# A change to a kernel

A Trainium2 kernel in Tile. Each change is traced through the code before it is run; then its result is given, and at the end why.

## The inputs

From the reference program:

~~~python
D_MODEL = 2048
BATCH = 1
SEQ = 512
DEPTH = 1
RMS_EPS = 1e-6
PLE_DIM = 256
SSD_HEAD_DIM = 64
SSD_INNER = D_MODEL
SSD_HEADS = SSD_INNER // SSD_HEAD_DIM
SSD_GROUPS = 4
SSD_STATE = 128
SSD_BC = SSD_GROUPS * SSD_STATE
SSD_CHUNK = 256
CONV_K = 4
CONV_CH = SSD_INNER + 2 * SSD_BC
POOL_WINDOWS = (2, 4, 8, 16)
POOL_WIDTH = D_MODEL
POOL_GROUPS = len(POOL_WINDOWS)
POOL_GROUP_W = POOL_WIDTH // POOL_GROUPS
ATTN_PATTERNS = ((128, 1), (512, 4), (2048, 16))
ATTN_HEAD_DIM = 128
ATTN_HEADS_PER_GROUP = 4
ATTN_HEADS = ATTN_HEADS_PER_GROUP * len(ATTN_PATTERNS)
ATTN_QKV_W = ATTN_HEADS * ATTN_HEAD_DIM
ATTN_OUT = ATTN_HEADS_PER_GROUP * ATTN_HEAD_DIM
ATTN_BLOCK = 128
N_BRANCHES = 3
IN_SIZES = (SSD_INNER, CONV_CH, SSD_HEADS,
            POOL_WIDTH, POOL_WIDTH,
            ATTN_QKV_W, ATTN_QKV_W, ATTN_QKV_W,
            ATTN_OUT,
            N_BRANCHES * D_MODEL)
N_IN = sum(IN_SIZES)
IN_SPLITS = tuple(int(s) for s in np.cumsum(IN_SIZES)[:-1])
~~~

The reference program's inputs, by name, type and shape:

~~~text
x: float32 [1, 512, 2048]
p: float32 [1, 1, 512, 256]
norm_g: float32 [1, 2048]
w_in: float32 [1, 2048, 20512]
conv_w: float32 [1, 4, 3072]
conv_b: float32 [1, 3072]
dt_bias: float32 [1, 32]
a_log: float32 [1, 32]
d_skip: float32 [1, 32]
ssd_norm_g: float32 [1, 2048]
w_br_ssd: float32 [1, 2048, 2048]
pool_w: float32 [1, 4, 512, 512]
pool_scale: float32 [1, 2048]
w_br_pool: float32 [1, 2048, 2048]
q_norm_g: float32 [1, 128]
k_norm_g: float32 [1, 128]
w_br_attn: float32 [1, 512, 2048]
w_out: float32 [1, 2048, 2048]
ple_norm_g: float32 [1, 2048]
w_ple_gate: float32 [1, 2048, 2048]
w_ple_proj: float32 [1, 256, 2048]
~~~

## The kernel

This version passes the check below.

~~~python
from collections import deque
from contextlib import ExitStack
import concourse.bass as bass
import concourse.tile as tile
from concourse import mybir
from concourse.masks import make_identity
from concourse._compat import with_exitstack
F32 = mybir.dt.float32
F32R = mybir.dt.float32r
AF = mybir.ActivationFunctionType
ALU = mybir.AluOpType
AX = mybir.AxisListType
PSUM = bass.MemoryType.PSUM
DRAM = bass.MemoryType.DRAM
L = 512
D = 2048
NT = 54
EPS = 1e-6
NEG = -3e38
SCALE = 128.0 ** -0.5
Z_SSD, XBC, BM, CM, DT = 0, 2048, 4096, 4608, 5120
U_POOL, Z_POOL, QO, KO, VO, Z_ATT, GATES = 5152, 7200, 9248, 10784, 12320, 13856, 14368
WINDOWS = (2, 4, 8, 16)
DIL = (1, 4, 4)
@with_exitstack
def hybrid_kernel(ctx: ExitStack, tc: tile.TileContext, x, p, norm_g, w_in, conv_w, conv_b, dt_bias, a_log,
                  d_skip, ssd_norm_g, w_br_ssd, pool_w, pool_scale, w_br_pool, q_norm_g, k_norm_g, w_br_attn,
                  w_out, ple_norm_g, w_ple_gate, w_ple_proj, out):
    nc = tc.nc
    V, A, G, PE = nc.vector, nc.scalar, nc.gpsimd, nc.tensor
    x, out = x[0], out[0]
    p, w_in, conv_w = p[0, 0], w_in[0], conv_w[0]
    w_br_ssd, pool_w, w_br_pool, w_br_attn = w_br_ssd[0], pool_w[0], w_br_pool[0], w_br_attn[0]
    w_out, w_ple_gate, w_ple_proj = w_out[0], w_ple_gate[0], w_ple_proj[0]
    const = ctx.enter_context(tc.tile_pool(name="const", bufs=1))
    big = ctx.enter_context(tc.tile_pool(name="big", bufs=2))
    tp = ctx.enter_context(tc.tile_pool(name="tp", bufs=NT))
    wp = ctx.enter_context(tc.tile_pool(name="wp", bufs=3))
    psum = ctx.enter_context(tc.tile_pool(name="psum", bufs=3, space=PSUM))
    dram = ctx.enter_context(tc.tile_pool(name="dram", bufs=1, space=DRAM))
    ctx.enter_context(tc.manual_schedule())
    def T(name="t", dtype=F32):
        return tp.tile([128, L], dtype, name=name, tag="t")
    def PS():
        return psum.tile([128, L], F32, name="ps", tag="s", bufs=3)
    def PG():
        return psum.tile([128, L], F32, name="pg", tag="g", bufs=5)
    def rows(t):
        return slice(t * 128, (t + 1) * 128)
    tasks, other = deque(), deque()
    now = {"t": 0}
    def step(q):
        while q:
            try:
                next(q[0])
                return
            except StopIteration:
                q.popleft()
    def tick():
        now["t"] += 1
        step(tasks)
        step(other)
    def flush():
        while tasks or other:
            tick()
    def fresh(t0, n):
        while now["t"] < t0 + n:
            yield
    plan, raws, parts = [], {}, {}
    state = {"dma": 0, "split": 0}
    EARLY = 6
    def load(n):
        while state["dma"] <= n and state["dma"] < len(plan):
            src, k, c = plan[state["dma"]]
            t = wp.tile([128, k, c], F32, name="raw", tag="raw", bufs=2)
            nc.sync.dma_start(out=t, in_=src.rearrange("(k p) c -> p k c", p=128))
            raws[state["dma"]] = t
            state["dma"] += 1
    def split(n):
        while state["split"] <= n and state["split"] < len(plan):
            i = state["split"]
            load(i)
            r = raws.pop(i)
            _, k, c = plan[i]
            if c == 32:
                hl = wp.tile([128, k, 2 * c], F32R, name="hi", tag="hi")
                A.copy(hl[:, :, 0:c], r)
                V.tensor_sub(hl[:, :, c:], r, hl[:, :, 0:c].bitcast(F32))
                parts[i] = hl
            else:
                hi = wp.tile([128, k, c], F32R, name="hi", tag="hi")
                lo = wp.tile([128, k, c], F32R, name="lo", tag="lo")
                A.copy(hi, r)
                (G if 1 < i < EARLY else V).tensor_tensor(lo, r, hi.bitcast(F32), op=ALU.subtract)
                parts[i] = (hi, lo)
            state["split"] += 1
            load(i + 2)
    jobs = []
    def product(ps, lh, ll, rh, rl, first, last):
        PE.matmul(ps, lhsT=lh, rhs=rh, start=first, stop=False)
        PE.matmul(ps, lhsT=lh, rhs=rl, start=False, stop=False)
        PE.matmul(ps, lhsT=ll, rhs=rh, start=False, stop=last)
    def job_a(w, c0, kn, xk, evac, pre=None, post=None):
        es = []
        for e in range(kn // 2):
            plan.append((w[e * 256:(e + 1) * 256, c0:c0 + L], 2, L))
            es.append(len(plan) - 1)
        def run():
            ps = {}
            for e, idx in enumerate(es):
                split(idx + (1 if idx < 4 else 2))
                hi, lo = parts.pop(idx)
                for t in range(4):
                    if e == 0:
                        ps[t] = PG()
                    for k in range(2):
                        kt = 2 * e + k
                        xh, xl = xk(kt, t)
                        product(ps[t], xh, xl, hi[:, k], lo[:, k], kt == 0, kt == kn - 1)
                if e == len(es) - 1:
                    for t in range(4):
                        evac(t, ps[t])
                    if post:
                        post()
                tick()
        jobs.append((pre, run))
    def job_b(w, c0, kn, xk, evac, pre=None, post=None, tiles=2):
        es = []
        for e in range(kn // 4):
            plan.append((w[e * 512:(e + 1) * 512, c0:c0 + tiles * 128], 4, tiles * 128))
            es.append(len(plan) - 1)
        def run():
            ps = {}
            for e, idx in enumerate(es):
                split(idx + 2)
                hi, lo = parts.pop(idx)
                for n in range(tiles):
                    if e == 0:
                        ps[n] = PG()
                    for k in range(4):
                        kt = 4 * e + k
                        xh, xl = xk(kt)
                        product(ps[n], hi[:, k, rows(n)], lo[:, k, rows(n)], xh, xl, kt == 0, kt == kn - 1)
                if e == len(es) - 1:
                    for n in range(tiles):
                        evac(n, ps[n])
                    if post:
                        post()
                tick()
        jobs.append((pre, run))
    def hook(f):
        jobs.append((f, lambda: None))
    ident = const.tile([128, 128], F32, name="ident")
    make_identity(nc, ident)
    cols = const.tile([128, 188], F32, name="cols")
    SG, PSC, PLG, CB, QK, CW, DSK = 0, 16, 32, 48, 72, 76, 172
    small = const.tile([128, 160], F32, name="small")
    small_at = {"n": 0}
    def sm(n):
        a = small_at["n"]
        small_at["n"] += n
        assert small_at["n"] <= 160
        return small[:, a:a + n]
    ss16, rt16 = sm(16), sm(16)
    ss16b, rt16b = sm(16), sm(16)
    scr16, scr16b = sm(16), sm(16)
    def rsqrt(dst, src, tmp, inv_n):
        V.tensor_scalar(src, src, inv_n, EPS, op0=ALU.mult, op1=ALU.add)
        A.activation(tmp, src, AF.Sqrt)
        V.reciprocal(dst, tmp)
        V.tensor_mul(tmp, dst, dst)
        V.tensor_mul(tmp, tmp, src)
        V.tensor_scalar(tmp, tmp, -0.5, 1.5, op0=ALU.mult, op1=ALU.add)
        V.tensor_mul(dst, dst, tmp)
    def split_to(hi, lo, src):
        A.copy(hi, src)
        V.tensor_sub(lo, src, hi.bitcast(F32))
    def split_scaled(hi, lo, ps, col):
        A.activation(hi, ps, AF.Identity, scale=col)
        V.scalar_tensor_tensor(lo, ps, col, hi.bitcast(F32), op0=ALU.mult, op1=ALU.subtract)
    def row_bcast(ap1, n, off=0):
        return bass.AP(tensor=ap1.tensor, offset=ap1.offset + off, ap=[[0, 128], [1, n]])
    ple_d = dram.tile([L, D], F32, name="ple_d")
    pT = {}
    def load_p():
        pt = []
        for i in range(2):
            t = T("p")
            nc.sync.dma_start(out=t.rearrange("q (t c) -> q t c", t=2),
                              in_=p[i * 256:(i + 1) * 256, :].rearrange("(t q) c -> q t c", q=128))
            pt.append(t)
        return pt
    xt = [[T("x") for _ in range(4)] for _ in range(4)]
    def load_xt(t):
        for j in range(4):
            nc.sync.dma_start(out=xt[t][j], in_=x[rows(t), j * L:(j + 1) * L])
    def load_columns():
        va, vb = T("va"), T("vb")
        V.memset(va[0:80, 0:128], 0.0)
        for o, ap, n in ((SG, ssd_norm_g, 16), (PSC, pool_scale, 16), (PLG, ple_norm_g, 16), (CB, conv_b, 24),
                         (QK, q_norm_g, 1), (QK + 1, k_norm_g, 1)):
            G.dma_start(out=va[o:o + n, 0:128], in_=ap[0].rearrange("(r c) -> r c", c=128))
        G.dma_start(out=vb[0:96, 0:128], in_=conv_w.rearrange("k (r c) -> (k r) c", c=128))
        for i in range(2):
            G.dma_start(out=cols[64 * i:64 * i + 64, DSK:DSK + 16],
                        in_=bass.AP(tensor=d_skip.tensor, offset=d_skip.offset + i, ap=[[0, 64], [2, 16]]))
        yield
        yield
        ps = PS()
        PE.transpose(ps[:, 0:76], va[0:76, 0:128], ident[0:76, 0:76])
        PE.transpose(ps[:, 128:224], vb[0:96, 0:128], ident[0:96, 0:96])
        V.tensor_copy(cols[:, 0:76], ps[:, 0:76])
        V.tensor_copy(cols[:, CW:CW + 96], ps[:, 128:224])
        V.tensor_mul(cols[:, QK + 2:QK + 3], cols[:, QK:QK + 1], cols[:, QK + 1:QK + 2])
    def col(o):
        return cols[:, o:o + 1]
    Hh = big.tile([128, 16, L], F32R, name="hh", tag="H")
    Hl = big.tile([128, 16, L], F32R, name="hl", tag="H")
    HT = [Hh, Hl]
    gb = []
    def warm(n):
        ps = PG()
        for _ in range(n):
            PE.matmul(ps[:, 0:128], lhsT=ident, rhs=ident, start=True, stop=True)
    def start():
        grow = T("grow")
        nc.sync.dma_start(out=grow[0:4], in_=norm_g.rearrange("o (r c) -> (o r) c", c=L))
        pt = load_p()
        load(0)
        load_xt(0)
        load(1)
        load_xt(1)
        load_xt(2)
        A.activation(scr16[:, 0:1], ident[:, 0:1], AF.Sqrt)
        def g_rows(j):
            ps = PG()
            PE.matmul(ps, lhsT=ident[0:4, j:j + 1].to_broadcast([4, 128]), rhs=grow[0:4], start=True, stop=True)
            gb.append(T("gb"))
            A.copy(gb[j], ps)
        warm(4)
        for kt in range(2):
            ps = PS()
            for t in range(4):
                c = (t % 2) * 256 + kt * 128
                PE.transpose(ps[:, rows(t)], pt[t // 2][:, c:c + 128], ident)
            pT[kt] = T("ph", F32R), T("pl", F32R)
            split_to(*pT[kt], ps)
        split(0)
        g_rows(0)
        g_rows(1)
        for j in range(2, 4):
            gb.append(T("gb"))
            G.dma_start(out=gb[j], in_=row_bcast(norm_g, L, j * L))
        load_xt(3)
    def x_sq(t):
        for j in range(4):
            sq = T("sq")
            A.activation(sq, xt[t][j], AF.Square, accum_out=ss16[:, 4 * t + j:4 * t + j + 1])
    def x_scale(t):
        V.tensor_reduce(rt16b[:, t:t + 1], ss16[:, 4 * t:4 * t + 4], axis=AX.X, op=ALU.add)
        rsqrt(rt16[:, t:t + 1], rt16b[:, t:t + 1], scr16[:, t:t + 1], 1.0 / D)
        for j in range(4):
            if j >= 2:
                G.tensor_scalar(xt[t][j], xt[t][j], rt16[:, t:t + 1], 1.0, op0=ALU.mult, op1=ALU.mult)
                G.tensor_tensor(xt[t][j], xt[t][j], gb[j], op=ALU.mult)
            else:
                V.scalar_tensor_tensor(xt[t][j], xt[t][j], rt16[:, t:t + 1], gb[j], op0=ALU.mult, op1=ALU.mult)
    def x_turn(t):
        for j in range(4):
            ps = PS()
            for k in range(4):
                PE.transpose(ps[:, rows(k)], xt[t][j][:, rows(k)], ident)
            pv = ps.rearrange("q (k c) -> q k c", k=4)
            hv, lv = Hh[:, 4 * j:4 * j + 4, rows(t)], Hl[:, 4 * j:4 * j + 4, rows(t)]
            A.copy(hv, pv)
            V.tensor_sub(lv, pv, hv.bitcast(F32))
    def x_norm():
        split(2)
        x_scale(1)
        x_sq(2)
        yield
        x_turn(0)
        split(3)
        x_scale(2)
        x_sq(3)
        yield
        x_turn(1)
        split(4)
        x_scale(3)
        yield
        x_turn(2)
        x_turn(3)
    def hk(kt):
        return HT[0][:, kt], HT[1][:, kt]
    def hkt(kt, t):
        return HT[0][:, kt, rows(t)], HT[1][:, kt, rows(t)]
    def ple_evac(j):
        def f(t, ps):
            o = T("ple")
            if t % 4:
                V.tensor_copy(o, ps)
            else:
                A.copy(o, ps)
            nc.sync.dma_start(out=ple_d[rows(t), j * L:(j + 1) * L], in_=o)
        return f
    hook(start)
    hook(lambda: (x_sq(0), split(1), x_scale(0), x_sq(1)))
    hook(lambda: tasks.append(x_norm()))
    for j in range(4):
        job_a(w_ple_proj, j * L, 2, lambda kt, t: (pT[kt][0][:, rows(t)], pT[kt][1][:, rows(t)]), ple_evac(j))
    hook(flush)
    hook(lambda: tasks.append(load_columns()))
    qT, kT, vv, oo, stat = {}, {}, {}, {}, {}
    masks = {}
    def make_masks():
        m = T("mask")
        masks["t"] = m
        G.memset(m, 0.0)
        G.affine_select(out=m[:, 0:128], in_=m[:, 0:128], compare_op=ALU.is_ge, fill=NEG, base=0,
                        pattern=[[1, 128]], channel_multiplier=-1)
        G.affine_select(out=m[:, 128:256], in_=m[:, 128:256], compare_op=ALU.is_ge, fill=NEG, base=0,
                        pattern=[[-1, 128]], channel_multiplier=1)
        G.affine_select(out=m[:, 256:384], in_=m[:, 256:384], compare_op=ALU.is_ge, fill=NEG, base=0,
                        pattern=[[-1, 128]], channel_multiplier=1)
        v = m[:, 384:388]
        V.tensor_reduce(v, ident.rearrange("q (a c) -> q c a", c=4), axis=AX.X, op=ALU.max)
        V.tensor_scalar(v, v, -NEG, NEG, op0=ALU.mult, op1=ALU.add)
        mv = m[:, 256:384].rearrange("q (a c) -> q a c", c=4)
        V.tensor_tensor(mv, mv, v[:, None, :].to_broadcast([128, 32, 4]), op=ALU.min)
    def qk_evac(raw, ss):
        def f(t, ps):
            q, sq = T("q"), T("sq")
            A.copy(q, ps)
            G.tensor_tensor(sq, q, q, op=ALU.mult)
            V.tensor_reduce(ss[:, 4 * t:4 * t + 4], sq.rearrange("q (h d) -> q h d", h=4), axis=AX.X, op=ALU.add)
            raw[t] = q
        return f
    def qk_norm(gi, raw, ss, rt, tmp, dst, is_k):
        rsqrt(rt, ss, tmp, 1.0 / 128)
        for t in range(4):
            qv = raw[t].rearrange("q (h d) -> q h d", h=4)
            V.tensor_mul(qv, qv, rt[:, 4 * t:4 * t + 4][:, :, None].to_broadcast([128, 4, 128]))
        yield
        yield
        r = DIL[gi]
        for h in range(4):
            ps = PS()
            for t in range(4):
                PE.transpose(ps[:, rows(t)], raw[t][:, rows(h)], ident)
            o = T("kT" if is_k else "qT")
            ov, iv = o, ps
            if r > 1:
                ov = o.rearrange("q (r i) -> q i r", r=r)
                iv = ps.rearrange("q (i r) -> q i r", r=r)
            if is_k:
                A.activation(ov, iv, AF.Identity, scale=col(QK + 2))
            else:
                A.copy(ov, iv)
            dst[gi, h] = o
            if h % 2 == 1:
                yield
    def attn_core(gi, t0):
        yield from fresh(t0, 2)
        nm, den = stat[gi]
        r = DIL[gi]
        for h in range(4):
            oo[gi, h] = T("o")
        for b in range(4):
            wide = gi == 0 and b > 0
            kw = 256 if wide else 128
            nh = L // kw
            k0 = (b - 1) * 128 if wide else b * 128
            if gi == 2:
                mask = masks["t"][:, 256:384]
            elif wide:
                mask = masks["t"][:, 0:256]
            else:
                mask = masks["t"][:, 128:256]
            es = []
            mx = sm_mx[:, 0:4]
            for z in range(4 // nh):
                ps = PS()
                for hh in range(nh):
                    h = z * nh + hh
                    PE.matmul(ps[:, hh * kw:(hh + 1) * kw], lhsT=qT[gi, h][:, rows(b)],
                              rhs=kT[gi, h][:, k0:k0 + kw], start=True, stop=True)
                e = T("e")
                ev = e.rearrange("q (h k) -> q h k", h=nh)
                V.tensor_add(ev, ps.rearrange("q (h k) -> q h k", h=nh),
                             mask[:, None, :].to_broadcast([128, nh, kw]))
                V.tensor_reduce(mx[:, z * nh:(z + 1) * nh], ev, axis=AX.X, op=ALU.max)
                es.append(e)
            V.tensor_scalar(nm[:, 4 * b:4 * b + 4], mx, -SCALE, None, op0=ALU.mult)
            for z in range(4 // nh):
                for hh in range(nh):
                    c = 4 * b + z * nh + hh
                    ev = es[z][:, hh * kw:(hh + 1) * kw]
                    A.activation(ev, ev, AF.Exp, bias=nm[:, c:c + 1], scale=SCALE, accum_out=den[:, c:c + 1])
            yield
            ets = []
            for z in range(4 // nh):
                ps = PS()
                for i in range(4):
                    PE.transpose(ps[:, rows(i)], es[z][:, rows(i)], ident)
                et = T("et")
                if z == 0:
                    A.copy(et, ps)
                else:
                    V.tensor_copy(et, ps)
                ets.append(et)
            yield
            ps = PS()
            for h in range(4):
                z, hh = divmod(h, nh)
                nk = kw // 128
                for kb in range(nk):
                    PE.matmul(ps[:, rows(h)], lhsT=vv[gi, k0 // 128 + kb][:, rows(h)],
                              rhs=ets[z][:, rows(hh * nk + kb)], start=kb == 0, stop=kb == nk - 1)
            for h in range(4):
                if gi == 0:
                    ov, iv = oo[gi, h][:, rows(b)], ps[:, rows(h)]
                else:
                    ov, iv = oo[gi, h].rearrange("q (i r) -> q r i", r=4)[:, b], ps[:, rows(h)]
                if h % 2:
                    V.tensor_copy(ov, iv)
                else:
                    A.copy(ov, iv)
            yield
        if gi == 2:
            other.append(combine())
    sm_mx = sm(4)
    for gi in range(3):
        stat[gi] = (sm(16), sm(16)) if gi == 0 else None
    st_more = const.tile([128, 64], F32, name="st_more")
    stat[1] = (st_more[:, 0:16], st_more[:, 16:32])
    stat[2] = (st_more[:, 32:48], st_more[:, 48:64])
    hook(make_masks)
    def v_perm(gi):
        def f(kt, t):
            if gi == 0:
                return hkt(kt, t)
            return tuple(HT[i][:, kt].rearrange("q (i r) -> q r i", r=4)[:, t] for i in range(2))
        return f
    def v_evac(gi):
        def f(t, ps):
            v = T("v")
            if t % 2:
                V.tensor_copy(v, ps)
            else:
                A.copy(v, ps)
            vv[gi, t] = v
        return f
    def attention(gi):
        rq, rk = {}, {}
        job_a(w_in, QO + gi * L, 16, hkt, qk_evac(rq, ss16),
              post=lambda: tasks.append(qk_norm(gi, rq, ss16, rt16, scr16, qT, False)))
        job_a(w_in, KO + gi * L, 16, hkt, qk_evac(rk, ss16b),
              post=lambda: tasks.append(qk_norm(gi, rk, ss16b, rt16b, scr16b, kT, True)))
        job_a(w_in, VO + gi * L, 16, v_perm(gi), v_evac(gi), post=lambda: tasks.append(attn_core(gi, now["t"])))
    for gi in range(3):
        attention(gi)
    zs_att, Ya = {}, {}
    def za_evac(j):
        def f(n, ps):
            z = T("za")
            A.activation(z, ps, AF.Silu)
            zs_att[2 * j + n] = z
        return f
    w_d = dram.tile([12, L], F32, name="w_d")
    def combine():
        rw = {}
        for gi in range(3):
            r = DIL[gi]
            for s in range(2):
                ps = PS()
                for b in range(4):
                    PE.transpose(ps[0:4, rows(b)], stat[gi][s][:, 4 * b:4 * b + 4], ident)
                o = T("st")
                ov, iv = o[0:4], ps[0:4]
                if r > 1:
                    ov = ov.rearrange("q (i r) -> q r i", r=r)
                    iv = iv.rearrange("q (r i) -> q r i", r=r)
                A.copy(ov, iv)
                rw[gi, s] = o
            yield
        m = T("mn")
        V.tensor_tensor(m[0:4], rw[0, 0][0:4], rw[1, 0][0:4], op=ALU.min)
        V.tensor_tensor(m[0:4], m[0:4], rw[2, 0][0:4], op=ALU.min)
        for gi in range(3):
            V.tensor_sub(rw[gi, 0][0:4], m[0:4], rw[gi, 0][0:4])
            A.activation(rw[gi, 0][0:4], rw[gi, 0][0:4], AF.Exp)
            G.tensor_tensor(rw[gi, 1][0:4], rw[gi, 0][0:4], rw[gi, 1][0:4], op=ALU.mult)
        yield
        z = rw[0, 1]
        V.tensor_add(z[0:4], z[0:4], rw[1, 1][0:4])
        V.tensor_add(z[0:4], z[0:4], rw[2, 1][0:4])
        for i in range(4):
            V.reciprocal(z[0:4, rows(i)], z[0:4, rows(i)])
            yield
        for gi in range(3):
            V.tensor_mul(rw[gi, 0][0:4], rw[gi, 0][0:4], z[0:4])
            G.dma_start(out=w_d[4 * gi:4 * gi + 4, :], in_=rw[gi, 0][0:4])
        yield
        yield
        for h in range(4):
            for gi in range(3):
                wb = T("wb")
                nc.sync.dma_start(out=wb, in_=row_bcast(w_d, L, (4 * gi + h) * L))
                rw[gi, h, "b"] = wb
            yield
            for gi in range(3):
                (V if gi == 0 else G).tensor_tensor(oo[gi, h], oo[gi, h], rw[gi, h, "b"], op=ALU.mult)
            yield
            o = oo[0, h]
            V.tensor_add(o, o, oo[1, h])
            V.tensor_add(o, o, oo[2, h])
            V.tensor_mul(o, o, zs_att[h])
            Ya[h] = o
    for j in range(2):
        job_b(w_in, Z_ATT + j * 256, 16, hk, za_evac(j))
    conv = {}
    def conv_evac(ct0):
        def f(n, ps):
            ct = ct0 + n
            a = T("cv")
            A.activation(a, ps, AF.Identity, bias=col(CB + ct), scale=col(CW + 72 + ct))
            for s in range(1, 4):
                V.scalar_tensor_tensor(a[:, s:], ps[:, :L - s], col(CW + (3 - s) * 24 + ct), a[:, s:],
                                       op0=ALU.mult, op1=ALU.add)
            A.activation(a, a, AF.Silu)
            conv[ct] = a
        return f
    dts = {}
    acT_d = dram.tile([128, 128], F32, name="acT_d")
    eaT_d = dram.tile([128, 128], F32, name="eaT_d")
    def dt_prep():
        d0 = T("dt0")
        dts["bias"], dts["a"] = d0[:, 0:32], d0[:, 32:64]
        dts["d0"] = d0
        for o, ap in ((0, dt_bias), (32, a_log)):
            nc.sync.dma_start(out=d0[:, o:o + 32], in_=row_bcast(ap, 32))
        A.activation(dts["a"], dts["a"], AF.Exp)
        c = T("tri")
        dts["c"] = c
        G.memset(c, 1.0)
        G.affine_select(out=c[:, 0:128], in_=c[:, 0:128], compare_op=ALU.is_ge, fill=0.0, base=0,
                        pattern=[[1, 128]], channel_multiplier=-1)
        dts["tri"], dts["one"] = c[:, 0:128], c[:, 128:256]
    hook(dt_prep)
    def dt_evac(ps):
        o = T("dtf")
        A.copy(o[0:64], ps[0:64])
        other.append(dt_task(o))
    def dt_task(o):
        d1, d2 = T("dt1"), T("dt2")
        d0 = dts["d0"]
        dt, da, acum, ea = (d1[:, rows(i)] for i in range(4))
        dec, etot, t1, t2 = (d2[:, rows(i)] for i in range(4))
        t3, t4 = d0[:, rows(1)], d0[:, rows(2)]
        dts.update(dt=dt, acum=acum, ea=ea, dec=dec, etot=etot)
        yield
        yield
        ps = PS()
        for c in range(4):
            PE.transpose(ps[:, c * 64:c * 64 + 64], o[0:64, rows(c)], ident[0:64, 0:64])
        cv = lambda a: a.rearrange("q (c h) -> q c h", c=4)
        bc = lambda a: a[:, None, :].to_broadcast([128, 4, 32])
        pv = ps[:, 0:256].rearrange("q (c s h) -> q c s h", c=4, s=2)
        V.tensor_tensor(cv(t1), pv[:, :, 0], bc(dts["bias"]), op=ALU.add)
        V.tensor_tensor(cv(t1), pv[:, :, 1], cv(t1), op=ALU.add)
        V.scalar_tensor_tensor(t2, t1, -1.0, t1, op0=ALU.mult, op1=ALU.max)
        A.activation(t2, t2, AF.Exp, scale=-1.0)
        yield
        V.tensor_scalar(t3, t2, 2.0, None, op0=ALU.add)
        V.reciprocal(t4, t3)
        V.tensor_mul(t2, t2, t4)
        V.tensor_mul(t3, t2, t2)
        yield
        V.tensor_scalar(t4, t3, 1.0 / 17, None, op0=ALU.mult)
        for k in (15, 13, 11, 9, 7, 5, 3):
            V.scalar_tensor_tensor(t4, t4, 1.0 / k, t3, op0=ALU.add, op1=ALU.mult)
        yield
        V.scalar_tensor_tensor(t4, t4, 1.0, t2, op0=ALU.add, op1=ALU.mult)
        V.tensor_scalar(t1, t1, 0.0, None, op0=ALU.max)
        V.scalar_tensor_tensor(dt, t4, 2.0, t1, op0=ALU.mult, op1=ALU.add)
        V.scalar_tensor_tensor(cv(da), cv(dt), -1.0, bc(dts["a"]), op0=ALU.mult, op1=ALU.mult)
        yield
        yield
        ps = PS()
        PE.matmul(ps[:, 0:128], lhsT=dts["tri"], rhs=da, start=True, stop=True)
        PE.matmul(ps[:, 128:256], lhsT=dts["one"], rhs=da, start=True, stop=True)
        V.tensor_copy(acum, ps[:, 0:128])
        A.activation(ea, ps[:, 0:128], AF.Exp)
        A.activation(etot, ps[:, 128:256], AF.Exp)
        V.tensor_sub(dec, ps[:, 128:256], acum)
        A.activation(dec, dec, AF.Exp)
        yield
        yield
        ps = PS()
        PE.transpose(ps[:, 0:128], acum, ident)
        PE.transpose(ps[:, 128:256], ea, ident)
        V.tensor_copy(t1, ps[:, 0:128])
        V.tensor_copy(t2, ps[:, 128:256])
        G.dma_start(out=acT_d[:, :], in_=t1)
        G.dma_start(out=eaT_d[:, :], in_=t2)
    btok, cbm = {}, {}
    def ssd_prep(t0):
        yield from fresh(t0, 2)
        for j in range(4):
            bt, ct = conv[16 + j], conv[20 + j]
            ps = PS()
            for c in range(4):
                PE.transpose(ps[:, rows(c)], bt[:, rows(c)], ident)
            btok[j] = T("btok")
            A.copy(btok[j], ps)
            ps = PS()
            for c in range(4):
                PE.matmul(ps[:, rows(c)], lhsT=bt[:, rows(c)], rhs=ct[:, rows(c)], start=True, stop=True)
            cbm[j] = T("cbm")
            V.tensor_mul(cbm[j].rearrange("q (c l) -> q c l", c=4), ps.rearrange("q (c l) -> q c l", c=4),
                         dts["tri"][:, None, :].to_broadcast([128, 4, 128]))
            yield
    bcs, bc_at = {}, {"n": 0}
    def load_bc(n):
        while bc_at["n"] <= min(n, 15):
            j, c = divmod(bc_at["n"], 4)
            b = [T("bc"), T("bc")]
            r = c * 32 + 8 * j
            for i in range(2):
                nc.sync.dma_start(out=b[i], in_=row_bcast(acT_d, L, (r + 4 * i) * 128))
            if c > 0:
                e = T("eb")
                for i in range(2):
                    nc.sync.dma_start(out=e[64 * i:64 * i + 64].rearrange("q (r l) -> q r l", r=4),
                                      in_=bass.AP(tensor=eaT_d.tensor, offset=eaT_d.offset + (r + i) * 128,
                                                  ap=[[0, 64], [256, 4], [1, 128]]))
                b.append(e)
            bcs[bc_at["n"]] = b
            bc_at["n"] += 1
    def ssd_core(j, t0):
        S = None
        hv = lambda a: a.rearrange("q (h d) -> q h d", h=8)
        def hb(name, c):
            return dts[name][:, c * 32 + 8 * j:c * 32 + 8 * j + 8][:, :, None].to_broadcast([128, 8, 64])
        st = {}
        def front(c):
            load_bc(4 * j + c + 2)
            bc = bcs.pop(4 * j + c)
            ps = PS()
            for k in range(4):
                PE.transpose(ps[:, rows(k)], conv[4 * j + k][:, rows(c)], ident)
            xtok, xdt, xdec = T("xtok"), T("xdt"), None
            A.copy(xtok, ps)
            G.tensor_tensor(hv(xdt), hv(xtok), hb("dt", c), op=ALU.mult)
            if c < 3:
                xdec = T("xdec")
                G.tensor_tensor(hv(xdec), hv(xdt), hb("dec", c), op=ALU.mult)
            for i in range(2):
                for h in range(4):
                    n = c * 32 + 8 * j + 4 * i + h
                    V.tensor_scalar(bc[i][:, rows(h)], bc[i][:, rows(h)], dts["acum"][:, n:n + 1], 0.0,
                                    op0=ALU.subtract, op1=ALU.min)
                A.activation(bc[i], bc[i], AF.Exp)
            st[c] = (bc, xdt, xdec)
        load_bc(4 * j)
        yield from fresh(t0, 2)
        front(0)
        yield
        for c in range(4):
            if c < 3:
                front(c + 1)
                yield
            bc, xdt, xdec = st.pop(c)
            for i in range(2):
                bv = bc[i].rearrange("q (h l) -> q h l", h=4)
                V.tensor_mul(bv, bv, cbm[j][:, rows(c)][:, None, :].to_broadcast([128, 4, 128]))
            if c > 0:
                po = PS()
                for k in range(4):
                    PE.matmul(po[:, rows(k)], lhsT=S[:, rows(k)], rhs=conv[20 + j][:, rows(c)],
                              start=True, stop=True)
                y = bc[2]
                V.tensor_mul(y, po, y)
            if c < 3:
                pst = PS()
                PE.matmul(pst, lhsT=btok[j][:, rows(c)], rhs=xdec, start=True, stop=True)
                if c == 0:
                    S = T("S")
                    V.tensor_copy(S, pst)
                else:
                    V.tensor_mul(hv(S), hv(S), hb("etot", c))
                    V.tensor_add(S, S, pst)
            yield
            pd = PS()
            for h in range(8):
                q = slice(64 * (h % 2), 64 * (h % 2) + 64)
                PE.matmul(pd[q, rows(h // 2)], lhsT=xdt[:, h * 64:h * 64 + 64], rhs=bc[h // 4][:, rows(h % 4)],
                          start=True, stop=True)
            if c > 0:
                V.tensor_add(y, y, pd)
            else:
                y = pd
            for k in range(4):
                o = conv[4 * j + k][:, rows(c)]
                V.scalar_tensor_tensor(o, o, col(DSK + 4 * j + k), y[:, rows(k)], op0=ALU.mult, op1=ALU.add)
            ssd_done[j] = c
            yield
    ssd_done = {}
    dt_job_entry = len(plan)
    plan.append((w_in[:, DT:DT + 32], 16, 32))
    def dt_run():
        split(dt_job_entry + 2)
        hl = parts.pop(dt_job_entry)
        ps = PG()
        for kt in range(16):
            xh, xl = hk(kt)
            PE.matmul(ps[0:64], lhsT=hl[:, kt], rhs=xh, start=kt == 0, stop=False)
            PE.matmul(ps[0:64], lhsT=hl[:, kt], rhs=xl, start=False, stop=kt == 15)
        dt_evac(ps)
        tick()
    jobs.append((None, dt_run))
    for ct in range(16, 24, 2):
        job_b(w_in, XBC + ct * 128, 16, hk, conv_evac(ct),
              post=(lambda: tasks.append(ssd_prep(now["t"]))) if ct == 22 else None)
    for j in range(4):
        for i in range(2):
            ct = 4 * j + 2 * i
            job_b(w_in, XBC + ct * 128, 16, hk, conv_evac(ct),
                  post=(lambda j=j: tasks.append(ssd_core(j, now["t"]))) if i else None)
    Y, Yh, Yl, sq_sum = conv, {}, {}, {}
    def z_evac(kt0):
        def f(n, ps):
            kt = kt0 + n
            assert ssd_done[kt // 4] == 3
            z = T("zs")
            A.activation(z, ps, AF.Silu)
            y = Y[kt]
            V.tensor_mul(y, y, z)
            A.activation(z, y, AF.Square)
            if kt == 0:
                sq_sum["t"] = z
            else:
                G.tensor_tensor(sq_sum["t"], sq_sum["t"], z, op=ALU.add)
        return f
    for kt in range(0, 16, 2):
        job_b(w_in, Z_SSD + kt * 128, 16, hk, z_evac(kt))
    def y_norm():
        yield
        s, r, v = sq_sum["t"], T("r"), T("v")
        ps = PS()
        PE.matmul(ps, lhsT=dts["one"], rhs=s, start=True, stop=True)
        V.tensor_scalar(v, ps, 1.0 / D, EPS, op0=ALU.mult, op1=ALU.add)
        A.activation(s, v, AF.Sqrt)
        for i in range(4):
            V.reciprocal(r[:, rows(i)], s[:, rows(i)])
        V.tensor_mul(s, r, r)
        V.tensor_mul(s, s, v)
        V.tensor_scalar(s, s, -0.5, 1.5, op0=ALU.mult, op1=ALU.add)
        V.tensor_mul(r, r, s)
        yield
        for k0 in range(0, 16, 3):
            ks = range(k0, min(k0 + 3, 16))
            for kt in ks:
                V.scalar_tensor_tensor(Y[kt], Y[kt], col(SG + kt), r, op0=ALU.mult, op1=ALU.mult)
            for kt in ks:
                Yh[kt], Yl[kt] = T("yh", F32R), T("yl", F32R)
                A.copy(Yh[kt], Y[kt])
                (V if kt % 3 == 0 else G).tensor_tensor(Yl[kt], Y[kt], Yh[kt].bitcast(F32), op=ALU.subtract)
            yield
    hook(lambda: tasks.append(y_norm()))
    m, gs, done = {}, {}, {i: 0 for i in range(16)}
    def gate_job(br, f):
        def ev(n, ps):
            g = T("g")
            A.activation(g, ps, AF.Sigmoid)
            gs[2 * f + n] = g
        job_b(w_in, GATES + br * D + f * 256, 16, hk, ev)
    def br_job(w, kn, xk, f, first, pre=None):
        def ev(n, ps):
            i = 2 * f + n
            done[i] += 1
            g = gs.pop(i)
            V.tensor_mul(g, g, ps)
            if first:
                m[i] = g
            else:
                G.tensor_tensor(m[i], m[i], g, op=ALU.add)
        job_b(w, f * 256, kn, xk, ev, pre=pre)
    def merge(br, w, kn, xk, first, pre=None, after_gates=None):
        gate_job(br, 0)
        for f in range(8):
            if f < 7:
                gate_job(br, f + 1)
            if f == 6 and after_gates:
                hook(after_gates)
            br_job(w, kn, xk, f, first, pre=pre if f == 0 else None)
    merge(0, w_br_ssd, 16, lambda kt: (Yh[kt], Yl[kt]), True, pre=flush)
    Yah = {}
    def ya_split():
        for h in range(4):
            a, b = T("yah", F32R), T("yal", F32R)
            split_to(a, b, Ya[h])
            Yah[h] = (a, b)
            yield
    hook(lambda: tasks.append(ya_split()))
    merge(2, w_br_attn, 4, lambda kt: Yah[kt], False, pre=flush)
    inv = const.tile([128, 16], F32, name="inv")
    def make_inv():
        for t in range(16):
            G.memset(inv[:, t:t + 1], 1.0 / (t + 1))
    hook(make_inv)
    Yp, Yph = {}, {}
    def pool_group(g):
        w = WINDOWS[g]
        u, zp, pl = {}, {}, {}
        def u_evac(i):
            def f(n, ps):
                u[2 * i + n] = T("u")
                A.copy(u[2 * i + n], ps)
            return f
        def pooled():
            for k in range(4):
                s = u[k]
                d = 1
                while d < w:
                    s2 = T("s")
                    V.tensor_copy(s2[:, 0:d], s[:, 0:d])
                    V.tensor_add(s2[:, d:], s[:, d:], s[:, :L - d])
                    s = s2
                    d *= 2
                q = T("q")
                V.scalar_tensor_tensor(q, s, 1.0 / w, u[k], op0=ALU.mult, op1=ALU.subtract)
                V.tensor_mul(s[:, 0:w - 1], s[:, 0:w - 1], inv[:, 0:w - 1])
                V.tensor_sub(q[:, 0:w - 1], s[:, 0:w - 1], u[k][:, 0:w - 1])
                a, b = T("plh", F32R), T("pll", F32R)
                split_to(a, b, q)
                pl[k] = (a, b)
                yield
        def zp_evac(i):
            def f(n, ps):
                zp[2 * i + n] = T("zp")
                A.activation(zp[2 * i + n], ps, AF.Silu)
            return f
        def lin_evac(i):
            def f(n, ps):
                k = 2 * i + n
                kt = 4 * g + k
                V.scalar_tensor_tensor(zp[k], ps, col(PSC + kt), zp[k], op0=ALU.mult, op1=ALU.mult)
                Yp[kt] = zp[k]
            return f
        for i in range(2):
            job_b(w_in, U_POOL + g * L + i * 256, 16, hk, u_evac(i),
                  post=(lambda: tasks.append(pooled())) if i else None)
        for i in range(2):
            job_b(w_in, Z_POOL + g * L + i * 256, 16, hk, zp_evac(i))
        for i in range(2):
            job_b(pool_w[g], i * 256, 4, lambda kt: pl[kt], lin_evac(i), pre=flush)
    for g in range(4):
        pool_group(g)
    def yp_split():
        for kt in range(16):
            a, b = T("yph", F32R), T("ypl", F32R)
            split_to(a, b, Yp[kt])
            Yph[kt] = (a, b)
            if kt % 2:
                yield
    hook(lambda: tasks.append(yp_split()))
    MT = {}
    def m_split():
        for i in range(16):
            assert done[i] == 3
            split_to(MT["h"][:, i], MT["l"][:, i], m[i])
            if i % 2:
                yield
    def after_gates():
        MT["h"] = big.tile([128, 16, L], F32R, name="mh", tag="H")
        MT["l"] = big.tile([128, 16, L], F32R, name="ml", tag="H")
        tasks.append(m_split())
    merge(1, w_br_pool, 16, lambda kt: Yph[kt], False, pre=flush, after_gates=after_gates)
    hook(flush)
    xn, Xh, Xl = {}, {}, {}
    def load_x(j):
        for t in range(4):
            xn[t, j] = T("xn")
            nc.sync.dma_start(out=xn[t, j], in_=x[rows(t), j * L:(j + 1) * L])
    def wo_evac(j):
        def f(t, ps):
            V.tensor_add(xn[t, j], xn[t, j], ps)
            sq = T("sq")
            A.activation(sq, xn[t, j], AF.Square, accum_out=ss16[:, 4 * t + j:4 * t + j + 1])
        return f
    def xn_task(j):
        yield
        for k in range(4):
            kt = 4 * j + k
            ps = PS()
            for t in range(4):
                PE.transpose(ps[:, rows(t)], xn[t, j][:, rows(k)], ident)
            Xh[kt], Xl[kt] = T("xh", F32R), T("xl", F32R)
            split_scaled(Xh[kt], Xl[kt], ps, col(PLG + kt))
            if k == 1:
                yield
        if j == 3:
            V.tensor_reduce(rt16b[:, 0:4], ss16.rearrange("q (t j) -> q t j", t=4), axis=AX.X, op=ALU.add)
            rsqrt(rt16[:, 0:4], rt16b[:, 0:4], scr16[:, 0:4], 1.0 / D)
    for j in range(4):
        job_a(w_out, j * L, 16, lambda kt, t: (MT["h"][:, kt, rows(t)], MT["l"][:, kt, rows(t)]), wo_evac(j),
              pre=lambda j=j: load_x(j), post=lambda j=j: tasks.append(xn_task(j)))
    ple = {}
    def load_ple(j):
        for t in range(4):
            ple[t] = T("ple")
            nc.sync.dma_start(out=ple[t], in_=ple_d[rows(t), j * L:(j + 1) * L])
    def gate_evac(j):
        def f(t, ps):
            s = T("sg")
            n = 2 if j == 3 and t == 3 else 1
            w = L // n
            for i in range(n):
                c = slice(i * w, (i + 1) * w)
                A.activation(s[:, c], ps[:, c], AF.Sigmoid, scale=rt16[:, t:t + 1])
                V.tensor_mul(s[:, c], s[:, c], ple[t][:, c])
                V.tensor_add(xn[t, j][:, c], xn[t, j][:, c], s[:, c])
                eng = nc.sync if j == 3 else G
                eng.dma_start(out=out[rows(t), j * L + i * w:j * L + (i + 1) * w], in_=xn[t, j][:, c])
        return f
    for j in range(4):
        job_a(w_ple_gate, j * L, 16, lambda kt, t: (Xh[kt][:, rows(t)], Xl[kt][:, rows(t)]), gate_evac(j),
              pre=(lambda j=j: load_ple(j)))
    for pre, run in jobs:
        if pre:
            pre()
        run()
    flush()
_INS = ['x', 'p', 'norm_g', 'w_in', 'conv_w', 'conv_b', 'dt_bias', 'a_log', 'd_skip', 'ssd_norm_g', 'w_br_ssd',
        'pool_w', 'pool_scale', 'w_br_pool', 'q_norm_g', 'k_norm_g', 'w_br_attn', 'w_out', 'ple_norm_g',
        'w_ple_gate', 'w_ple_proj']
_OUTS = [((1, 512, 2048), 'float32')]
def kernel(**inputs):
    import numpy as _np
    import concourse.bacc as _bacc
    import concourse.tile as _tile
    from concourse import mybir as _mybir
    from concourse.bass_utils import run_bass_kernel_spmd as _run
    nc = _bacc.Bacc("TRN2", target_bir_lowering=False, num_devices=1)
    arrays, args = {}, []
    for name in _INS:
        a = _np.ascontiguousarray(inputs[name])
        arrays[f"in_{name}_dram"] = a
        args.append(nc.dram_tensor(f"in_{name}_dram", a.shape, _mybir.dt.from_np(a.dtype), kind="ExternalInput").ap())
    for i, (shape, dtype) in enumerate(_OUTS):
        dt = _mybir.dt.from_np(_np.dtype(dtype))
        args.append(nc.dram_tensor(f"out_{i}_dram", shape, dt, kind="ExternalOutput").ap())
    with _tile.TileContext(nc) as tc:
        hybrid_kernel(tc, *args)
    r = _run(nc, [arrays], core_ids=[0])
    got = tuple(r.results[0][f"out_{i}_dram"] for i in range(len(_OUTS)))
    return got[0]
~~~

## The check

Each version is built for the chip and then run in the instruction-level simulator with its race detector on. The run must end, and the outputs must be finite and agree with the reference within bounds. A version can fail by a data race, a semaphore race, a deadlock, NaN or inf, wrong values, a read of memory that it has not written, or a refusal by the build. The simulator fills memory that was never written with NaN and refuses most reads of bytes that still belong to an earlier tile. Tile gives a tile its slot at its first write; tiles of one tag take their slots in the order in which the code first writes them, while other ready work may be reordered; a deadlock over slots is found when the kernel is built.

## Change 1, to the kernel above

~~~diff
--- before.py
+++ after.py
@@ -14,7 +14,7 @@
 DRAM = bass.MemoryType.DRAM
 L = 512
 D = 2048
-NT = 54
+NT = 50
 EPS = 1e-6
 NEG = -3e38
 SCALE = 128.0 ** -0.5
@@ -72,7 +72,7 @@
     def load(n):
         while state["dma"] <= n and state["dma"] < len(plan):
             src, k, c = plan[state["dma"]]
-            t = wp.tile([128, k, c], F32, name="raw", tag="raw", bufs=2)
+            t = wp.tile([128, k, c], F32, name="raw", tag="raw", bufs=4)
             nc.sync.dma_start(out=t, in_=src.rearrange("(k p) c -> p k c", p=128))
             raws[state["dma"]] = t
             state["dma"] += 1
@@ -94,7 +94,7 @@
                 (G if 1 < i < EARLY else V).tensor_tensor(lo, r, hi.bitcast(F32), op=ALU.subtract)
                 parts[i] = (hi, lo)
             state["split"] += 1
-            load(i + 2)
+            load(i + 4)
     jobs = []
     def product(ps, lh, ll, rh, rl, first, last):
         PE.matmul(ps, lhsT=lh, rhs=rh, start=first, stop=False)
~~~

### Trace

1. Diff, hunk by hunk.
   - `NT = 50`: the pool `tp` has `bufs=NT`, so tag "t", shared by every `T()` tile ([128, 512] 4-byte, 2 KiB per partition), goes from 54 slots to 50.
   - `tag="raw", bufs=4`: the weight staging tag goes from 2 to 4 slots.
   - `load(i + 4)`: the sync-queue prefetch inside `split` runs four plan entries ahead instead of two.

2. Space. The largest raw tile is 2×512 or 4×256 fp32, which is 4096 B; two more slots add 8192 B per partition. Four fewer "t" slots remove 4×2048 = 8192 B. The net change is zero bytes, so the build has exactly the space it had.

3. Can the deeper prefetch wait on itself? First trip: `start` calls `load(0)` and `load(1)`, then `split(0)` reads raw 0 with `A.copy(hi, r)` and the subtract, and then `load(4)` issues raws 2, 3 and 4. Raw 4 needs the slot of raw 0, whose two readers are already written above it. A middle trip, `split(100)`, loads raw 104 into the slot freed by raw 100. On the last trips, `state["dma"] < len(plan)` stops the loop. Every source in `plan` is an input weight, so an earlier load reads nothing that the kernel writes. `load_xt(3)` now queues behind raw 4, a delay whose wait is met by `split(0)`.

4. Does tag "t" ever hold more than 50 live tiles? The start phase: 16 `xt`, 1 `grow`, 2 `p`, 4 `pT`, 4 `gb`, about 27 plus short-lived ones. Attention holds at most 12 `oo`, one group's 12 q/k/v tiles, the next group's tiles and a few scores, well under 50.

5. SSD phase, `ssd_core(2)` at `front(2)`: `conv` 0–15 (16), `conv` 22–23 (2), `btok` and `cbm` (4), `d1`, `d2` and `tri` (3), `Ya` (4), `sq_sum` (1). Three chunks of three `bc` tiles plus two from `load_bc(12)` make 11; S 1; `xdt`/`xdec` of chunk 1, 2; `xtok`, `xdt`, `xdec` of chunk 2, 3. The total is 47, since `d0` was last read in `dt_task`. This phase fits.

6. Merge 0. `pre=flush` at f = 0 finishes `y_norm`, leaving 16 `Yh` and 16 `Yl`, 32 tiles. Each is read by every `br_job` through `lambda kt: (Yh[kt], Yl[kt])`, up to f = 7. The four `Ya` tiles (`oo[0, h]`) are also live: their reader, `split_to(a, b, Ya[h])`, sits in `ya_split`, hooked after this whole merge. Base: 36.

7. The gates are added to that. `g = T("g")` makes two tiles per gate job; `if first: m[i] = g` keeps each as the accumulator, so none is freed during merge 0. The loop issues `gate_job(br, f + 1)` before `br_job(..., f, ...)`:
   - after gates 0 and 1: 4, total 40;
   - after gate 4: 10, total 46;
   - after gate 6: 14, total 50, every slot taken;
   - gate 7, written before `br_job` f = 6: `gs[14]` is the 51st and `gs[15]` the 52nd.
   With 54 slots the 52 fit, which agrees with the passing version.

8. Could anything release a slot before `gs[14]` is written? `Yh`/`Yl` need the f = 7 matmuls, `Ya` needs `ya_split`, and `m` tiles are read in merges 2 and 1 and by `m_split`. All of these come later. The f = 7 product itself ends in `V.tensor_mul(g, g, ps)` with `g` = `gs[14]`. The write of `gs[14]` is a ScalarE `A.activation`; the whole kernel is under `tc.manual_schedule()`, which makes each engine issue its instructions in the order written, so later `A.copy(hi, r)` weight splits stand behind it, and the later matmuls need those splits. The wait is therefore circular.

9. Remaining place, merge 1: 16 `m`, 32 `Yph`/`Ypl` and four gates make 52 again, a second shortage of the same kind, reached later.

10. Weighing: the prefetch and the space close. The slot count of tag "t" falls short by two in merge 0, because `tc.manual_schedule()` keeps every engine in the order written, first writes follow code order and no release precedes them. Slot deadlocks are found when the kernel is built, so the forecast is a deadlock at build, before any value is computed.

Verdict before the run: it deadlocks (chance of passing: 3 in 100).

### Result

The version deadlocked.

~~~text
DeadlockException: Deadlock detected!
Tile g_9394 (needed by I-9395, InstActivation from kernel.py::775) is waiting for a slot of tag 't' of pool 'tp' (bufs=50); all of that tag's slots are held by g_7703, g_7705, g_7889, g_7891, g_8144, g_8146, g_8394, g_8396, g_8644, g_8646, g_8894, g_8896, g_9144, g_9146, o_1491, o_1492, o_1493, o_1494, yh_7661, yh_7665, yh_7669, yh_7710, yh_7714, yh_7718, yh_7757, yh_7761, yh_7765, yh_7802, yh_7806, yh_7810, yh_7847, yh_7851, yh_7855, yh_7894, yl_7662, yl_7666, yl_7670, yl_7711, yl_7715, yl_7719, yl_7758, yl_7762, yl_7766, yl_7803, yl_7807, yl_7811, yl_7848, yl_7852, yl_7856, yl_7895.
Tile raw_9402 (needed by I-9403, InstDMACopy from kernel.py::76) is waiting for a slot of tag 'raw' (without tag= or offset=, a tile's tag is its name) of pool 'wp' (bufs=4); all of that tag's slots are held by raw_9276, raw_9308, raw_9338, raw_9368.
If the tiles on a line above must be live at the same time, raise bufs= for their tag or give some of them another tag.
  line 954, in kernel: with _tile.TileContext(nc) as tc:
~~~

## Trying a fix

Steps 7 and 8 found it: `g_9394` is `gs[14]`; 14 g, 4 o, 16 yh and 16 yl hold all 50. Merge 0 needs 52 slots, which leaves space for three raws. `yp_split` and `gate_evac(0)` reach 53, so each must shed a tile.

~~~diff
--- before.py
+++ after.py
@@ -15,5 +15,5 @@
 L = 512
 D = 2048
-NT = 50
+NT = 52
 EPS = 1e-6
 NEG = -3e38
@@ -73,5 +73,5 @@
         while state["dma"] <= n and state["dma"] < len(plan):
             src, k, c = plan[state["dma"]]
-            t = wp.tile([128, k, c], F32, name="raw", tag="raw", bufs=4)
+            t = wp.tile([128, k, c], F32, name="raw", tag="raw", bufs=3)
             nc.sync.dma_start(out=t, in_=src.rearrange("(k p) c -> p k c", p=128))
             raws[state["dma"]] = t
@@ -95,5 +95,5 @@
                 parts[i] = (hi, lo)
             state["split"] += 1
-            load(i + 4)
+            load(i + 3)
     jobs = []
     def product(ps, lh, ll, rh, rl, first, last):
@@ -863,5 +863,5 @@
             split_to(a, b, Yp[kt])
             Yph[kt] = (a, b)
-            if kt % 2:
+            if kt % 4 == 3:
                 yield
     hook(lambda: tasks.append(yp_split()))
@@ -914,5 +914,5 @@
     def gate_evac(j):
         def f(t, ps):
-            s = T("sg")
+            s = ps
             n = 2 if j == 3 and t == 3 else 1
             w = L // n
~~~

Space matches the passing kernel: one raw more, two "t" slots fewer. Merge 0 peaks at 52. `yp_split` now ends before gate 1 is evacuated: 51, then 52 in merge 1. `gate_evac(0)` keeps its sigmoid in PSUM: 16 `xn`, 32 `Xh`/`Xl` and 4 `ple` make 52. The SSD phase peaks near 47. The counts leave no spare slot, so one overlooked tile would deadlock; the in-place fp32 PSUM writes are the smaller risk. Chance of passing: 88 in 100.

The patched version passed the check.

The run confirms that 52 slots suffice for the simulator's check; the patched version was not run on a chip. The patch cures the fault. It gives up one of the two added raws and one entry of prefetch depth. The yield in `yp_split` and `s = ps` were never tested alone, so the need for each rests on counting.

## Why change 1 failed

Two rules decide: slots are given at first writes in code order, which comes from the check's text, and under `tc.manual_schedule()` each engine issues its instructions in the order written. A tile that finds all `bufs` slots held waits until a holder has had its last access. Other ready work may be reordered only where no order is fixed; here `tc.manual_schedule()` fixes each engine's order, so an access written later in the code can still run first only on another engine that needs nothing behind the blocked activation, and the message shows that no holder was released. Before the change, 54 slots stood against a highest counted demand of 53, with one to spare. The stalled raw is likely a consequence, since the splits that would free its slots stand behind the blocked activation.

On a chip. The build stops while the instructions are being ordered, so no program exists and nothing reaches a chip.

The trace in hindsight. Steps 6 to 8 decided it: the base of 36, the 14 gate tiles and the 51st request are what the message bears out.

Step 9 undercounts: "make 52 again". In that version `yp_split` handles kt 14 and 15 at the eighth tick, after the evacuation of gate 1, so `Yp[15]` is still live when `ypl` 15 is written: 16 + 32 + 4 + 1 = 53 (not run).

The step also names merge 1 as the only remaining place. The last phase holds 16 `xn`, 32 `Xh`/`Xl`, 4 `ple` and one `sg`, again 53 (not run). The patched version has neither shortage: `yp_split` ends before gate 1 is evacuated, and the sigmoid stays in PSUM.

The build got as far as gate 7 of merge 0, so steps 4 and 5 were right to let the earlier phases through with 50 slots.

To carry over. When a change lowers `bufs` of a tag shared by many tiles, count the live tiles at each phase's peak, including results kept as accumulators, inputs held for a later merge and tiles requested one job ahead, and compare every peak with the new number.
